# A change to a kernel

A Trainium2 kernel in raw Bass. Each change is traced through the code before it is run; then its result is given, and at the end why.

## The inputs

From the reference program:

~~~python
D_MODEL = 1024
BATCH = 1
SEQ = 512
DEPTH = 1
DEC_BATCH = 1
DEC_SEQ = 2048
PAST_LEN = 128
N_MEM = 256
BRANCH_W = 512
N_BRANCH = 3
EPS = 1e-6
GLA_HEADS = 4
GLA_DK = 64
GLA_DV = 128
GLA_RANK = 16
GLA_TAU = 16.0
GLA_CHUNK = 64
GLA_Q = GLA_HEADS * GLA_DK
GLA_V = GLA_HEADS * GLA_DV
DIFF_HEADS = 4
DIFF_HD = 64
DIFF_DV = 2 * DIFF_HD
DIFF_QK = DIFF_HEADS * 2 * DIFF_HD
DIFF_V = DIFF_HEADS * DIFF_DV
Q_BLOCK = 128
CROSS_HEADS = 4
CROSS_HD = 128
CROSS_Q = CROSS_HEADS * CROSS_HD
SPLITS = (GLA_Q, GLA_Q, GLA_V, 2 * GLA_RANK, BRANCH_W,
          DIFF_QK, DIFF_QK, DIFF_V, BRANCH_W,
          CROSS_Q, BRANCH_W, N_BRANCH * D_MODEL)
IN_COLS = GLA_Q * 2 + GLA_V + 2 * GLA_RANK + BRANCH_W + DIFF_QK * 2 + DIFF_V + BRANCH_W + CROSS_Q + BRANCH_W + N_BRANCH * D_MODEL
kernel_name = "hybrid_gla_diffattn_memxattn_encoder"
_drawn_inputs = setup_inputs
def setup_inputs(seed: int = 0) -> dict:
    key = jax.random.key(seed)
    ks = jax.random.split(key, 17)
    f32 = jnp.float32
    nrm = lambda k, s: jax.random.normal(k, s, f32)
    return {
        "x_prompt": nrm(ks[0], (BATCH, SEQ, D_MODEL)),
        "x_sample": nrm(ks[1], (DEC_BATCH, DEC_SEQ, D_MODEL)),
        "mem_prompt": nrm(ks[2], (BATCH, N_MEM, D_MODEL)),
        "mem_sample": nrm(ks[3], (DEC_BATCH, N_MEM, D_MODEL)),
        "norm_g": 1.0 + 0.02 * nrm(ks[4], (DEPTH, D_MODEL)),
        "w_in": nrm(ks[5], (DEPTH, D_MODEL, IN_COLS)) * D_MODEL ** -0.5,
        "gla_gate_w2": nrm(ks[6], (DEPTH, 2, GLA_RANK, GLA_Q)) * GLA_RANK ** -0.5,
        "gla_gate_b": 0.1 * nrm(ks[7], (DEPTH, 2, GLA_Q)),
        "gla_norm_g": 1.0 + 0.02 * nrm(ks[8], (DEPTH, GLA_DV)),
        "diff_lambda": 0.1 * nrm(ks[9], (DEPTH, 4, DIFF_HD)),
        "diff_norm_g": 1.0 + 0.02 * nrm(ks[10], (DEPTH, DIFF_DV)),
        "mem_norm_g": 1.0 + 0.02 * nrm(ks[11], (DEPTH, D_MODEL)),
        "w_mem_kv": nrm(ks[12], (DEPTH, D_MODEL, 2 * CROSS_Q)) * D_MODEL ** -0.5,
        "w_branch": nrm(ks[13], (DEPTH, N_BRANCH, BRANCH_W, D_MODEL)) * BRANCH_W ** -0.5,
        "w_out": nrm(ks[14], (DEPTH, D_MODEL, D_MODEL)) * D_MODEL ** -0.5,
        "final_norm_g": 1.0 + 0.02 * nrm(ks[15], (D_MODEL,)),
    }
def setup_inputs(seed=0):
    import zlib
    import numpy as np
    out = dict(_drawn_inputs(seed))
    spreads = {}
    factors = {'norm_g': 3.57,
     'gla_gate_b': 4.502,
     'gla_norm_g': 8.0,
     'diff_lambda': 8.0,
     'diff_norm_g': 8.0,
     'mem_norm_g': 8.0,
     'final_norm_g': 2.859}
    for name, (base, spread) in spreads.items():
        noise = np.random.default_rng([zlib.crc32(name.encode()), seed]).standard_normal(out[name].shape)
        drawn = base * np.exp(spread * noise) if base else spread * noise
        out[name] = __import__('jax').numpy.asarray(drawn.astype(out[name].dtype))
    for name, factor in factors.items():
        out[name] = (out[name] * factor).astype(out[name].dtype)
    return out
~~~

## The kernel

This version passes the check below. Parts that the changes do not touch are left out, as marked.

~~~python
import concourse.bass as bass
from concourse import mybir
from contextlib import ExitStack
import numpy as np
FP32 = mybir.dt.float32
FP32R = mybir.dt.float32r
I32 = mybir.dt.int32
ALU = mybir.AluOpType
ACT = mybir.ActivationFunctionType
AXX = mybir.AxisListType.X
P = 128
D = 1024
KT = D // P
SEQS = (512, 2048)
TOK = sum(SEQS)
# ... lines 16 to 18 left out
CH = 512
EPS = 1e-6
LAMBDA_INIT = 0.2
H = 4
GK = 64
GV = 128
RANK = 16
TAU = 16.0
W = 512
N_FEAT = 16
# ... lines 29 to 32 left out
LEVELS = (64, 32, 16, 8, 4, 2, 1)
class Mem:
    def __init__(self, nc, ctx, phase):
        self.nc, self.ctx, self.phase = nc, ctx, phase
        self.allocated = []
    def sb(self, name, shape, dtype=FP32):
        return self.ctx.enter_context(self.nc.sbuf_tensor(f"{self.phase}_{name}", shape, dtype))
    def ps(self, name, shape):
        return self.ctx.enter_context(self.nc.psum_tensor(f"{self.phase}_{name}", shape, FP32))
    def sem(self, name):
        s = self.nc.alloc_semaphore(f"{self.phase}_{name}")
        self.allocated.append(s)
        return s
# ... lines 46 to 51 left out
    def sems(self, name, n):
        return [self.sem(f"{name}{i}") for i in range(n)]
# ... lines 54 to 57 left out
class Chain:
    def __init__(self, engine, semaphore, base=0):
        self.engine, self.semaphore, self.base, self.n = engine, semaphore, base, 0
# ... lines 61 to 68 left out
    for _ in range(3):
# ... lines 70 to 76 left out
def phase_norm(nc, x_all, gains, ident_dram, hT_hi, hT_lo):
    with ExitStack() as ctx:
        m = Mem(nc, ctx, "norm")
        B = 2
# ... lines 81 to 84 left out
        ident = m.sb("ident", [P, P])
# ... lines 86 to 99 left out
        block = m.block()
# ... lines 101 to 104 left out
        def _(sp):
            sp.dma_start(gain[:, :, :], gains).then_inc(consts_in, 16)
            sp.dma_start(ident[:, :], ident_dram).then_inc(consts_in, 16)
            with sp.Fori(0, n) as i:
                for b in range(B):
                    sp.wait_ge(normed, i * B)
                    sp.dma_start(x[:, b, :], rows(x_all, i * (B * P) + b * P, P)).then_inc(x_in[b], 16)
# ... lines 112 to 131 left out
        def _(dve):
            dve.wait_ge(consts_in, 32)
            for g, (i0, i1) in enumerate(((0, n_x), (n_x, n))):
                with dve.Fori(i0, i1) as i:
                    for b in range(B):
# ... lines 137 to 145 left out
                        for j in range(2):
                            half = slice(4 * j, 4 * j + 4)
# ... lines 148 to 151 left out
        def _(pe):
            pe.wait_ge(consts_in, 32)
            with pe.Fori(0, n) as i:
                for b in range(B):
                    pe.wait_ge(normed, i * B + (b + 1))
                    pe.wait_ge(lo_ready, i * B)
                    for k in range(KT):
                        done = pe.transpose(tp[:, b, k // 4, (k % 4) * P:(k % 4 + 1) * P], xn[:, b, k * P:(k + 1) * P], ident[:, :])
                    done.then_inc(transposed, 1)
def phase_project(nc, name, hT_hi, hT_lo, first_token, n_chunks, w_stream, n_stream, w_narrow, w_values, featT, narrowT, values):
    with ExitStack() as ctx:
        m = Mem(nc, ctx, name)
        NV, NN = len(w_values), len(w_narrow)
        SLOTS, BANKS, TT, COLS = 2, 4, CH // P, W // P
# ... lines 166 to 181 left out
        stored = m.sems("stored", SLOTS)
        block = m.block()
        def resident_piece(u):
# ... lines 185 to 187 left out
            cols = slice(c * P, (c + 1) * P)
# ... lines 189 to 195 left out
        def _(sp):
# ... lines 197 to 200 left out
            with sp.Fori(0, n_chunks) as c:
                sp.wait_ge(unit_done, c * per)
                for k in range(KT):
                    cols = bass.ds(c * CH + first_token, CH)
# ... lines 205 to 223 left out
        def _(pool):
            for u in range(n_split):
                _, hi, lo = resident_piece(u)
                pool.wait_ge(hi_split, u + 1)
                pool.tensor_tensor(lo, raw[:, u % SLOTS], hi, ALU.subtract).then_inc(lo_split, 1)
            with pool.Fori(0, n_chunks) as c:
                with pool.Fori(0, n_stream // SLOTS) as i:
                    for s in range(SLOTS):
                        pool.wait_ge(hi_split, c * n_stream + i * SLOTS + (n_split + s + 1))
                        pool.tensor_tensor(w_lo[:, s], raw[:, raw_slot[s]], w_hi[:, s], ALU.subtract).then_inc(lo_split, 1)
        @block.tensor
        def _(pe):
            with pe.Fori(0, n_chunks) as c:
                for u in range(n_resident):
# ... lines 238 to 242 left out
                    for k in range(KT):
# ... lines 244 to 247 left out
                        else:
                            v, t = divmod(u - NN, TT)
                            tok = slice(t * P, (t + 1) * P)
# ... lines 251 to 263 left out
        def _(act):
            act.preload_act_table(ACT.Exp)
            with act.Fori(0, n_chunks) as c:
                for u in range(n_resident):
# ... lines 268 to 277 left out
                    act.dma_start(dst, out[:, s]).then_inc(stored[s], 16)
                with act.Fori(0, n_stream // BANKS) as i:
                    for b in range(BANKS):
# ... lines 281 to 283 left out
                        act.wait_ge(stored[s], c * (16 * out_per[s]) + i * (16 * BANKS // SLOTS) + 16 * (out_before[s] + b // SLOTS))
                        act.activation(out[:, s], acc[:, (n_resident + b) % BANKS], ACT.Copy).then_inc(evacuated, 1)
                        act.wait_ge(evacuated, unit)
                        dst = featT[bass.ds(i * BANKS + b, 1), :, bass.ds(c * CH, CH)].rearrange("o p t -> p (o t)")
                        act.dma_start(dst, out[:, s]).then_inc(stored[s], 16)
            for s in range(SLOTS):
                act.wait_ge(stored[s], n_chunks * 16 * out_per[s])
def phase_decay(nc, narrowT, w2, L_hi, L_lo):
    with ExitStack() as ctx:
        m = Mem(nc, ctx, "decay")
        B, N2 = 4, 2 * H * GK
        K = 2 * RANK + 1
# ... lines 296 to 302 left out
        glr_in = m.sems("glr_in", B)
# ... lines 304 to 308 left out
        stored = m.sems("stored", B)
        block = m.block()
        n = TOK // P // B
        @block.sync
        def _(sp):
            sp.dma_start(weights[:, :], w2).then_inc(weights_in, 16)
            with sp.Fori(0, n) as i:
                for b in range(B):
                    sp.wait_ge(logits_ready, i * B)
                    sp.dma_start(glr[0:K - 1, b], narrowT[0:K - 1, bass.ds(i * (B * P) + b * P, P)]).then_inc(glr_in[b], 16)
                for b in range(B):
                    dst = bass.ds(i * (B * P) + b * P, P)
                    sp.wait_ge(lo_ready, i * B + (b + 1))
                    sp.dma_start(L_hi[dst, :], hi[:, b].bitcast(FP32)).then_inc(stored[b], 16)
                    sp.dma_start(L_lo[dst, :], lo[:, b].bitcast(FP32)).then_inc(stored[b], 16)
            for b in range(B):
                sp.wait_ge(stored[b], n * 32)
        @block.tensor
        def _(pe):
            pe.wait_ge(weights_in, 16)
            pe.wait_ge(ones_ready, 1)
            with pe.Fori(0, n) as i:
                for b in range(B):
                    pe.wait_ge(glr_in[b], i * 16 + 16)
                    pe.wait_ge(L_ready, i * B)
                    pe.matmul(logits[:, b], glr[:, b], weights[:, :], start=True, stop=True).then_inc(logits_ready, 1)
        @block.scalar
        def _(act):
            act.preload_act_table_set("natural_log_exp_and_others")
            with act.Fori(0, n) as i:
                for b in range(B):
                    step = Chain(act, act_steps, i * (3 * B) + 3 * b)
                    act.wait_ge(logits_ready, i * B + (b + 1))
                    step(act.activation(mag[:, b], logits[:, b], ACT.Abs))
                    step(act.activation(expo[:, b], mag[:, b], ACT.Exp, scale=-1.0))
                    act.wait_ge(L_ready, i * B)
                    step(act.activation(log[:, b], expo[:, b], ACT.Ln, bias=1.0))
        @block.vector
        def _(dve):
            dve.memset(glr[K - 1:K, :, :], 1.0).then_inc(ones_ready, 1)
            with dve.Fori(0, n) as i:
                for b in range(B):
                    dve.wait_ge(act_steps, i * (3 * B) + (3 * b + 3))
                    dve.wait_ge(stored[b], i * 32)
                    dve.scalar_tensor_tensor(L[:, b], logits[:, b], 0.0, log[:, b], ALU.min, ALU.subtract).then_inc(L_ready, 1)
                    dve.wait_ge(L_ready, i * B + (b + 1))
                    dve.tensor_copy(hi[:, b], L[:, b]).then_inc(hi_ready, 1)
                    dve.wait_ge(hi_ready, i * B + (b + 1))
                    dve.tensor_tensor(lo[:, b], L[:, b], hi[:, b], ALU.subtract).then_inc(lo_ready, 1)
N_TYPES = len(LEVELS) + 2
LAST, INTER = 0, N_TYPES - 1
def gla_matrices():
    sums = np.zeros((2, P, N_TYPES, P), np.float32)
    pairs = np.zeros((2, len(LEVELS), P, P), np.int32)
    s, x = np.meshgrid(np.arange(P), np.arange(P), indexing="ij")
    sums[0, :, LAST], sums[0, :, INTER] = s > x, s <= x
    for n, half in enumerate(LEVELS):
        block, odd = x // half, (x // half) % 2 == 1
        sums[0, :, 1 + n] = np.where(odd, (block * half <= s) & (s <= x), (x < s) & (s < (block + 1) * half))
        pairs[0, n] = odd & (s // half == block - 1)
    sums[1] = sums[0, ::-1, :, ::-1]
    pairs[1] = pairs[0, :, ::-1, ::-1]
    picked = np.zeros((P, 2, len(LEVELS), P // 2), np.int32)
    for d in range(2):
        for n, half in enumerate(LEVELS):
            picked[:, d, n] = pairs[d, n].reshape(P, P // (2 * half), 2, half)[:, :, 1 - d].reshape(P, P // 2)
    return np.ascontiguousarray(sums.transpose(1, 0, 2, 3)), picked
def queries(ap, n, d):
    half = LEVELS[n]
    if len(ap.shape) == 2:
        return ap.rearrange("p (n two m) -> p n two m", two=2, m=half)[:, :, 1 - d, :]
    return ap.rearrange("p h (n two m) -> p h n two m", two=2, m=half)[:, :, :, 1 - d, :]
def phase_gla_forward(nc, featT, L_hi_dram, L_lo_dram, v_dram, sums_dram, picked_dram, diag_dram, ident_dram,
                      o_dram, qb_dram, kb_dram, decb_dram):
    with ExitStack() as ctx:
        m = Mem(nc, ctx, "glaf")
        S, PAIRS, NL = 2, H // 2, len(LEVELS)
        GROUP = 3
        LG = 4
        qk = m.sb("qk", [P, S, 4, P])
        L_hi, L_lo = (m.sb(f"L_{s}", [P, S, 2, PAIRS, P], FP32R) for s in ("hi", "lo"))
        v = m.sb("v", [P, S, H, GV])
        sums_raw = m.sb("sums_raw", [P, 2, N_TYPES * P])
        sums = m.sb("sums", [P, 2, N_TYPES * P], FP32R)
        picked = m.sb("picked", [P, 2, NL, P // 2], I32)
# ... lines 394 to 420 stand in the diff
        o_ready = m.sem("o_ready")
# ... lines 422 to 588 stand in the diff
        S, PAIRS = 2, H // 2
        qb = m.sb("qb", [P, S, PAIRS, P])
        kb = m.sb("kb", [P, S, PAIRS, P])
        dec = m.sb("dec", [P, S, PAIRS])
        v = m.sb("v", [P, S, H, GV])
        o = m.sb("o", [P, S, H * GV])
        total = m.sb("total", [P, H, GV])
        sq = m.sb("sq", [P, H, GV])
        normed_o = m.sb("normed_o", [P, S, H, GV])
        gain = m.sb("gain", [P, GV])
        ident = m.sb("ident", [P, P])
        stat = m.sb("stat", [P, 4, H])
        state = m.sb("state", [P, PAIRS, GV])
        out = m.sb("out", [P, S, H, P])
        o_ps = m.ps("o_ps", [P, S, 2, 512])
        d_ps = m.ps("d_ps", [P, S, 512])
        t_ps = m.ps("t_ps", [P, S, H, P])
        consts_in = m.sem("consts_in")
        tile_in = m.sems("tile_in", S)
        loads_started = m.sem("loads_started")
        o_done = m.sem("o_done")
        delta_done = m.sem("delta_done")
        cleared = m.sem("cleared")
        state_ready = m.sem("state_ready")
        steps = m.sem("steps")
        normed = m.sem("normed")
        turned = m.sem("turned")
        copied = m.sem("copied")
        stored = m.sems("stored", S)
        block = m.block()
        STEPS = 4 + RSQRT_STEPS
        GROUPS = [(0, SEQS[0] // P, 0), (SEQS[0] // P, TOK // P, SEQS[0])]
        def groups(engine, body):
            for group, (j0, j1, first) in enumerate(GROUPS):
                with engine.Fori(0, (j1 - j0) // S) as i:
                    for b in range(S):
                        t0 = engine.snap((first + (j1 - j0 - 1 - b) * P) - i * (S * P))
                        body(i * S + (j0 + b), i + j0 // S, b, group, t0)
        @block.sync
        def _(sp):
            sp.dma_start(gain[:, :], gain_dram).then_inc(consts_in, 16)
            sp.dma_start(ident[:, :], ident_dram).then_inc(consts_in, 16)
            def load(n, i, b, group, t0):
                sp.wait_ge(normed, i * S)
                sp.wait_ge(state_ready, i * S)
                sp.sem_inc(loads_started, 1)
                tok = bass.ds(t0, P)
                sp.dma_start(qb[:, b].rearrange("p a t -> p (a t)"), qb_dram[tok, :]).then_inc(tile_in[b], 16)
                sp.dma_start(kb[:, b].rearrange("p a t -> p (a t)"), kb_dram[tok, :]).then_inc(tile_in[b], 16)
                sp.dma_start(dec[:, b], decb_dram[tok, :]).then_inc(tile_in[b], 16)
                sp.dma_start(v[:, b].rearrange("p h v -> p (h v)"), v_dram[tok, :]).then_inc(tile_in[b], 16)
                sp.dma_start(o[:, b], o_dram[tok, :]).then_inc(tile_in[b], 16)
            groups(sp, load)
        @block.tensor
        def _(pe):
            pe.wait_ge(consts_in, 32)
            def tile(n, i, b, group, t0):
                pe.wait_ge(tile_in[b], i * 80 + 80)
                pe.wait_ge(cleared, group + 1)
                pe.wait_ge(state_ready, n)
                pe.wait_ge(normed, i * S)
                for h in range(H):
                    r = slice(GK * (h % 2), GK * (h % 2 + 1))
                    done = pe.matmul(o_ps[:, b, h % 2, h // 2 * GV:(h // 2 + 1) * GV], qb[r, b, h // 2], state[r, h // 2], start=True, stop=True)
                done.then_inc(o_done, 1)
# ... lines 654 to 656 left out
                done.then_inc(delta_done, 1)
# ... lines 658 to 661 left out
                done.then_inc(turned, 1)
            groups(pe, tile)
        @block.vector
        def _(dve):
            dve.wait_ge(consts_in, 32)
            dve.tensor_scalar(gain[:, :], gain[:, :], GK ** -0.5, None, ALU.mult).then_inc(steps, 1)
            def tile(n, i, b, group, t0):
                dve.wait_ge(o_done, n + 1)
                dve.wait_ge(delta_done, n + 1)
                for a in range(PAIRS):
                    done = dve.scalar_tensor_tensor(state[:, a], state[:, a], dec[:, b, a:a + 1], d_ps[:, b, a * GV:(a + 1) * GV], ALU.mult, ALU.add)
                done.then_inc(state_ready, 1)
# ... lines 674 to 682 left out
                dve.wait_ge(turned, i * S)
# ... lines 684 to 686 left out
            for group, (j0, j1, first) in enumerate(GROUPS):
                if group:
                    dve.wait_ge(o_done, j0)
                    dve.wait_ge(state_ready, j0)
                dve.memset(state[:, :, :], 0.0).then_inc(cleared, 1)
                dve.wait_ge(cleared, group + 1)
# ... lines 693 to 696 left out
        def _(act):
            act.preload_act_table(ACT.Exp)
            def tile(n, i, b, group, t0):
                act.wait_ge(turned, n + 1)
                act.wait_ge(stored[b], i * 16)
                act.activation(out[:, b].rearrange("p h t -> p (h t)"), t_ps[:, b].rearrange("p h t -> p (h t)"), ACT.Copy).then_inc(copied, 1)
                act.wait_ge(copied, n + 1)
                act.dma_start(oT[0:H, :, bass.ds(t0, P)].rearrange("h p t -> p h t"), out[:, b]).then_inc(stored[b], 16)
            groups(act, tile)
            for b in range(S):
                act.wait_ge(stored[b], TOK // P // S * 16)
def phase_diff(nc, name, featT, v_dram, first, T, alibi_dram, slopes_dram, lambda_dram, ident_dram, o_dram):
    with ExitStack() as ctx:
        m = Mem(nc, ctx, name)
        S, HD, G, LAG = 2, 64, 4, 5
        nq, half = T // P, min(T, 1024)
# ... lines 713 to 732 left out
        ident = m.sb("ident", [P, P])
        stat = m.sb("stat", [P, S, 10])
        MAX, NEG_MAX, SUM, RATIO = 0, 4, 6, 8
# ... lines 736 to 739 left out
        t_ps = m.ps("t_ps", [P, 2, G * P])
        oT_ps = m.ps("oT_ps", [P, G * P])
        o_ps = m.ps("o_ps", [P, G, P])
        consts_in = m.sem("consts_in")
        cleared = m.sem("cleared")
        k_in, k_hi_ready, k_ready = (m.sem(f"k_{s}") for s in ("in", "hi_ready", "ready"))
        v_in, v_hi_ready, v_ready = (m.sem(f"v_{s}") for s in ("in", "hi_ready", "ready"))
# ... lines 747 to 759 left out
        turned = m.sem("turned")
# ... lines 761 to 767 left out
        stored = m.sems("stored", 2)
        sp_passed, act_passed, dve_passed, pool_passed = (m.sem(f"{e}_passed") for e in ("sp", "act", "dve", "pool"))
# ... lines 770 to 772 left out
        block = m.block()
        class Unit:
            def __init__(self, c, u):
# ... lines 776 to 790 left out
        def turns(engine, body):
            with engine.Fori(0, BODIES) as c:
                for u in range(U):
                    body(Unit(c, u), True)
            for u in range(LAG):
                body(Unit(BODIES, u), False)
        def slot(u, c):
# ... lines 798 to 832 left out
        def _(pool):
# ... lines 834 to 844 left out
            def turn(u, has_scores):
# ... lines 846 to 857 left out
        def _(pe):
# ... lines 859 to 864 left out
            def scores(u, b):
                i, cols = keys(b)
# ... lines 867 to 899 left out
            def turn(u, has_scores):
# ... lines 901 to 918 left out
        def _(act):
# ... lines 920 to 930 left out
            def exponentials(u, b):
                i, cols = keys(b)
                s, h = (u.old_slot, u.old_h) if i else (u.slot, u.h)
                act.wait_ge(max_ready, u.n * 2 + (1 - i))
                act.sem_inc(act_passed, 1)
                act.activation(p[:, s, i, cols], p[:, s, i, cols], ACT.Exp, bias=stat[:, s, NEG_MAX + i:NEG_MAX + i + 1],
                               scale=one(slopes, h + 1)[:, 1:2], accum_out=parts[:, s, i, b % halves:b % halves + 1]).then_inc(p_ready, 1)
# ... lines 938 to 1081 left out
def phase_cross(nc, featT, kT_dram, v_dram, ident_dram, o_dram):
    with ExitStack() as ctx:
        m = Mem(nc, ctx, "cross")
        S, HD = 2, P
# ... lines 1086 to 1093 left out
        ident = m.sb("ident", [P, P])
# ... lines 1095 to 1097 left out
        t_ps = m.ps("t_ps", [P, 2, 2, 512])
        o_ps = m.ps("o_ps", [P, S, H, HD])
# ... lines 1100 to 1106 left out
        turned = m.sem("turned")
# ... lines 1108 to 1110 left out
        stored = m.sems("stored", S)
        block = m.block()
        GROUPS = [(g, j0 // S, j1 // S) for g, (j0, j1) in enumerate([(0, SEQS[0] // P), (SEQS[0] // P, TOK // P)])]
# ... lines 1114 to 1119 left out
        def _(sp):
            sp.dma_start(ident[:, :], ident_dram).then_inc(consts_in, 16)
            for g in range(2):
                rows_of = slice(g * N_MEM, (g + 1) * N_MEM)
                sp.dma_start(kT[:, g], kT_dram[:, :, rows_of].rearrange("h p s -> p h s")).then_inc(consts_in, 16)
                sp.dma_start(v[:, g], v_dram[rows_of, :].rearrange("(n p) v -> p n v", p=P)).then_inc(consts_in, 16)
            def load(n, i, b, g):
                sp.wait_ge(scores_done, i * S)
                sp.dma_start(q[:, b], featT[CQ_BLOCK:CQ_BLOCK + H, :, bass.ds(n * P, P)].rearrange("h p t -> p h t")).then_inc(q_in[b], 16)
            tiles(sp, load)
# ... lines 1130 to 1187 left out
def phase_heads(nc, diff_o, cross_o, gains_dram, ident_dram, oT):
    with ExitStack() as ctx:
        m = Mem(nc, ctx, "heads")
        S, NO = 2, 2
# ... lines 1192 to 1194 left out
        ident = m.sb("ident", [P, P])
        stat = m.sb("stat", [P, 4, H])
        out = m.sb("out", [P, S, NO, H * P])
        t_ps = m.ps("t_ps", [P, S, NO, H * P])
# ... lines 1199 to 1202 left out
        turned = m.sem("turned")
        copied = m.sem("copied")
        stored = m.sems("stored", S)
        block = m.block()
# ... lines 1207 to 1209 left out
        def _(sp):
            sp.dma_start(gain[:, :], gains_dram).then_inc(consts_in, 16)
            sp.dma_start(ident[:, :], ident_dram).then_inc(consts_in, 16)
            for g, (t0, t1) in enumerate(((0, SEQS[0]), (SEQS[0], TOK))):
                heads = diff_o[g][2 * CH:, :].rearrange("(h t) v -> t h v", h=H)
                with sp.Fori(0, (t1 - t0) // P // S) as i:
                    for b in range(S):
                        sp.wait_ge(turned, i * S + t0 // P)
                        sp.dma_start(o[:, b, 0], heads[bass.ds(i * (S * P) + b * P, P)]).then_inc(o_in[b], 16)
                        sp.dma_start(o[:, b, 1].rearrange("p h v -> p (h v)"), cross_o[bass.ds(i * (S * P) + (b * P + t0), P), :]).then_inc(o_in[b], 16)
# ... lines 1220 to 1262 left out
def phase_merge(nc, x_all, hT_hi, hT_lo, oT, w_z, w_gb, w_o, final_gain, ident_dram, y):
    with ExitStack() as ctx:
        m = Mem(nc, ctx, "merge")
        S, NZ, NG, NO, NB, WT = 2, 12, 24, KT, 3, W // P
# ... lines 1267 to 1281 left out
        ident = m.sb("ident", [P, P])
# ... lines 1283 to 1299 left out
        turned = m.sem("turned")
# ... lines 1301 to 1303 left out
        block = m.block()
# ... lines 1305 to 1356 left out
        def split_hi(act, c, n, s, kt, free=True):
# ... lines 1358 to 1407 left out
        def _(pool):
            def low(c, n, s, kt):
                pool.wait_ge(hi_split, c * UNITS + n + 1)
                pool.tensor_tensor(w_lo[:, s, 0:kt], raw[:, s, 0:kt], w_hi[:, s, 0:kt], ALU.subtract).then_inc(lo_split, 1)
            with pool.Fori(0, NC) as c:
                for first, count, kt in ((0, NZ, KT), (NZ, NG, RAW), (COMB, NO, KT)):
                    with pool.Fori(0, count // S) as i:
                        for s in range(S):
                            low(c, i * S + (first + s), s, kt)
# ... lines 1417 to 1516 left out
    featT, glrT = scratch("featT", N_FEAT, P, TOK), scratch("glrT", P, TOK)
    memkT, mem_v = scratch("memkT", H, P, MEM), scratch("mem_v", MEM, W)
    gla_v, diff_v = scratch("gla_v", TOK, W), scratch("diff_v", TOK, W)
    L_hi, L_lo = scratch("L_hi", TOK, W), scratch("L_lo", TOK, W)
# ... lines 1521 to 1552 left out
    sums, picked = gla_matrices()
# ... lines 1554 to 1591 left out
~~~

## The check

Each version is built for the chip and then run in the instruction-level simulator with its race detector on. The run must end, and the outputs must be finite and agree with the reference within bounds. A version can fail by a data race, a semaphore race, a deadlock, NaN or inf, wrong values, a read of memory that it has not written, or a refusal by the build. The simulator fills memory that was never written with NaN and refuses most reads of bytes that still belong to an earlier tile.

## Change 1, to the kernel above

~~~diff
--- before.py
+++ after.py
@@ -394,27 +394,27 @@
         diag = m.sb("diag", [P, P])
         ident = m.sb("ident", [P, P])
         X = m.sb("X", [P, 2, PAIRS, N_TYPES, P])
-        Q = m.sb("Q", [P, 2, PAIRS, N_TYPES - 1, P])
-        K = m.sb("K", [P, 2, PAIRS, N_TYPES - 1, P])
+        Q = m.sb("Q", [P, S, 2, PAIRS, N_TYPES - 1, P])
+        K = m.sb("K", [P, S, 2, PAIRS, N_TYPES - 1, P])
         k_tok = m.sb("k_tok", [P, 2, PAIRS, P])
-        att = m.sb("att", [P, 2, PAIRS, P])
+        att = m.sb("att", [P, S, 2, PAIRS, P])
         o = m.sb("o", [P, S, H * GV])
         state = m.sb("state", [P, PAIRS, GV])
-        z_ps = m.ps("z_ps", [P, 3, 512])
-        att_ps = m.ps("att_ps", [P, 2, LG, PAIRS, P // 2])
-        o_ps = m.ps("o_ps", [P, 2, 512])
-        td_ps = m.ps("td_ps", [P, 2, PAIRS, P])
-        t_ps, d_ps = td_ps[:, 0], td_ps[:, 1]
+        dec = m.sb("dec", [P, S, 2, PAIRS])
+        z_ps = m.ps("z_ps", [P, 2, 512])
+        att_ps = m.ps("att_ps", [P, 2, 2, LG, PAIRS, P // 2])
+        otd_ps = m.ps("otd_ps", [P, 2, 2, PAIRS, P])
+        o_ps, d_ps, t_ps = otd_ps[:, :, 0], otd_ps[:, 0, 1], otd_ps[:, 1, 1]
         consts_in = m.sem("consts_in")
-        loads_started = m.sem("loads_started")
         sums_ready = m.sem("sums_ready")
         qk_in, L_in, v_in = (m.sems(n, S) for n in ("qk_in", "L_in", "v_in"))
         z_done = m.sem("z_done")
         x_ready = m.sem("x_ready")
-        mixed = m.sem("mixed")
+        dec_ready = m.sem("dec_ready")
+        q_mixed = m.sem("q_mixed")
+        k_mixed = m.sem("k_mixed")
         pairs_done = m.sem("pairs_done")
         picked_done = m.sem("picked_done")
-        picks_started = m.sem("picks_started")
         turned = m.sem("turned")
         k_ready = m.sem("k_ready")
         o_done = m.sem("o_done")
@@ -422,167 +422,273 @@
         delta_done = m.sem("delta_done")
         state_ready = m.sem("state_ready")
         cleared = m.sem("cleared")
-        stored = m.sems("stored", S)
-        back_stored = m.sem("back_stored")
-        dec = m.sb("dec", [P, PAIRS])
-        dec_ready = m.sem("dec_ready")
+        stored, qb_stored, dec_stored = (m.sems(n, S) for n in ("stored", "qb_stored", "dec_stored"))
+        kb_stored = m.sem("kb_stored")
+        sp_passed, dve_passed, pool_passed = (m.sem(f"{e}_passed") for e in ("sp", "dve", "pool"))
         block = m.block()
-        Z, NGR = 2 * PAIRS, -(-NL // LG)
-        PG, PK = 1 + 2 * NGR, 1 + 2 * NL
-        TILES = [(0, SEQS[0] // P), (SEQS[0] // P, TOK // P)]
+        N, Z, ZU = TOK // P, 2 * PAIRS, 2 * PAIRS * (N_TYPES // GROUP)
+        E, PICKED0, X0 = 1 + 2 * NL, 4, 1
+        GROUPS = ((0, 1, 2), (3, 4, 5, 6), (7, 8, 9, 10), (11, 12, 13, 14))
+        NG = len(GROUPS)
+        second = SEQS[0] // P
+        class Tile:
+            def __init__(self, i, c):
+                self.n, self.b, self.turn = i * S + c, c % S, i + c // S
+        def turns(engine, body, first_too=True):
+            body(Tile(0, 0), Tile(0, 1), None, False)
+            for i0, i1 in ((0, second // S - 1), (second // S - 1, second // S), (second // S, N // S - 1)):
+                with engine.Fori(i0, i1) as i:
+                    for c in (1, 2):
+                        body(Tile(i, c), Tile(i, c + 1), Tile(i, c - 1), i1 == second // S and c == 2)
+            body(Tile(0, N - 1), None, Tile(0, N - 2), False)
+        def place(e):
+            g = next(g for g, events in enumerate(GROUPS) if e in events)
+            return g % 2, (e + 1 if g == 0 else e - GROUPS[g][0])
         @block.sync
         def _(sp):
             for dst, src in ((sums_raw, sums_dram), (picked, picked_dram), (diag, diag_dram), (ident, ident_dram)):
                 sp.dma_start(dst[tuple(slice(None) for _ in dst.shape)], src).then_inc(consts_in, 16)
-            with sp.Fori(0, TOK // P // S) as i:
-                for b in range(S):
-                    sp.wait_ge(delta_done, i * S)
-                    sp.sem_inc(loads_started, 1)
-                    tok = bass.ds(i * (S * P) + b * P, P)
-                    sp.dma_start(L_hi[:, b].rearrange("p d a c -> p (d a c)").bitcast(FP32), L_hi_dram[tok, :]).then_inc(L_in[b], 16)
-                    sp.dma_start(L_lo[:, b].rearrange("p d a c -> p (d a c)").bitcast(FP32), L_lo_dram[tok, :]).then_inc(L_in[b], 16)
-                    sp.dma_start(qk[:, b], featT[0:4, :, tok].rearrange("n p t -> p n t")).then_inc(qk_in[b], 16)
-                    sp.dma_start(v[:, b].rearrange("p h v -> p (h v)"), v_dram[tok, :]).then_inc(v_in[b], 16)
+            def load(t, free):
+                tok = bass.ds(t.n * P, P)
+                if free:
+                    sp.wait_ge(z_done, (t.n - 1) * ZU)
+                    sp.sem_inc(sp_passed, 1)
+                sp.dma_start(L_hi[:, t.b].rearrange("p d a c -> p (d a c)").bitcast(FP32), L_hi_dram[tok, :]).then_inc(L_in[t.b], 16)
+                sp.dma_start(L_lo[:, t.b].rearrange("p d a c -> p (d a c)").bitcast(FP32), L_lo_dram[tok, :]).then_inc(L_in[t.b], 16)
+                if free:
+                    sp.wait_ge(pairs_done, (t.n - 2) * NG + 3)
+                    sp.sem_inc(sp_passed, 1)
+                sp.dma_start(qk[:, t.b], featT[0:4, :, tok].rearrange("n p t -> p n t")).then_inc(qk_in[t.b], 16)
+                if free:
+                    sp.wait_ge(delta_done, t.n - 1)
+                    sp.sem_inc(sp_passed, 1)
+                sp.dma_start(v[:, t.b].rearrange("p h v -> p (h v)"), v_dram[tok, :]).then_inc(v_in[t.b], 16)
+            for c in range(S):
+                load(Tile(0, c), False)
+            with sp.Fori(0, N // S - 1) as i:
+                for c in range(S):
+                    load(Tile(i, S + c), True)
         @block.tensor
         def _(pe):
             pe.wait_ge(consts_in, 64)
             pe.wait_ge(sums_ready, 1)
-            def tile(j, i, b, group):
-                pe.wait_ge(L_in[b], i * 32 + 32)
-                for d in range(2):
-                    for a in range(PAIRS):
-                        pe.wait_ge(x_ready, j * Z + (d * PAIRS + a))
-                        for g in range(N_TYPES // GROUP):
-                            cols = slice(g * GROUP * P, (g + 1) * GROUP * P)
-                            for n, half in enumerate((L_hi, L_lo)):
-                                done = pe.matmul(z_ps[:, g, 0:GROUP * P], half[:, b, d, a], sums[:, d, cols],
-                                                 start=n == 0, stop=n == 1)
-                        done.then_inc(z_done, 1)
-                pe.wait_ge(qk_in[b], i * 16 + 16)
-                pe.wait_ge(picked_done, j * PK)
+            def decay_sums(t, k):
+                d, a, c = k // (ZU // 2), k // 3 % PAIRS, k % 3
+                if k == 0:
+                    pe.wait_ge(L_in[t.b], t.turn * 32 + 32)
+                pe.wait_ge(x_ready, t.n * ZU + (k - 1 + X0))
+                for n, half in enumerate((L_hi, L_lo)):
+                    done = pe.matmul(z_ps[:, k % 2, 0:GROUP * P], half[:, t.b, d, a], sums[:, d, c * GROUP * P:(c + 1) * GROUP * P],
+                                     start=n == 0, stop=n == 1)
+                done.then_inc(z_done, 1)
+            def pairs(t, e):
+                bank, slot = place(e)
+                if e == 0:
+                    pe.wait_ge(qk_in[t.b], t.turn * 16 + 16)
+                if e in (1, 1 + NL):
+                    pe.wait_ge(q_mixed, t.n * Z + (PAIRS if e == 1 else Z))
+                    pe.wait_ge(k_mixed, t.n * Z + (PAIRS if e == 1 else Z))
+                for n, events in enumerate(GROUPS):
+                    if e == events[0]:
+                        pe.wait_ge(picked_done, t.n * E + (PICKED0 + (GROUPS[n - 2][-1] + 1 - (E if n < 2 else 0))))
                 for h in range(H):
                     r = slice(GK * (h % 2), GK * (h % 2 + 1))
-                    done = pe.matmul(att_ps[:, h % 2, h // 2].rearrange("p a t -> p (a t)"),
-                                     qk[r, b, PAIRS + h // 2], qk[r, b, h // 2], start=True, stop=True)
-                done.then_inc(pairs_done, 1)
-                for d in range(2):
-                    pe.wait_ge(mixed, j * Z + (d + 1) * PAIRS)
-                    for g in range(NGR):
-                        pe.wait_ge(picked_done, j * PK + (1 + d * NL + LG * g))
-                        for n in range(LG * g, min(LG * g + LG, NL)):
-                            for h in range(H):
-                                r = slice(GK * (h % 2), GK * (h % 2 + 1))
-                                done = pe.matmul(att_ps[:, h % 2, n % LG, h // 2], K[r, d, h // 2, 1 + n],
-                                                 queries(Q[r, d, h // 2, n], n, d), start=True, stop=True)
-                        done.then_inc(pairs_done, 1)
-                    pe.wait_ge(k_ready, j * 2 + d)
-                    pe.wait_ge(state_ready, j)
-                    for a in range(PAIRS):
-                        done = pe.transpose(t_ps[:, a], K[:, d, a, LAST], ident[:, :])
-                    done.then_inc(turned, 1)
-                pe.wait_ge(v_in[b], i * 16 + 16)
-                pe.wait_ge(picked_done, j * PK + PK)
+                    if e == 0:
+                        done = pe.matmul(att_ps[:, bank, h % 2, 0:PAIRS].rearrange("p l a t -> p l (a t)")[:, h // 2],
+                                         qk[r, t.b, PAIRS + h // 2], qk[r, t.b, h // 2], start=True, stop=True)
+                    else:
+                        d, n = divmod(e - 1, NL)
+                        done = pe.matmul(att_ps[:, bank, h % 2, slot, h // 2], K[r, t.b, d, h // 2, 1 + n],
+                                         queries(Q[r, t.b, d, h // 2, n], n, d), start=True, stop=True)
+                if any(e == events[-1] for events in GROUPS):
+                    done.then_inc(pairs_done, 1)
+            def turn_keys(t, d):
+                pe.wait_ge(k_ready, t.n * 2 + d)
+                pe.wait_ge(o_ready, t.n)
+                for a in range(PAIRS):
+                    done = pe.transpose(t_ps[:, a], K[:, t.b, d, a, LAST], ident[:, :])
+                done.then_inc(turned, 1)
+            def output(t, group):
+                pe.wait_ge(v_in[t.b], t.turn * 16 + 16)
+                pe.wait_ge(picked_done, t.n * E + (E + PICKED0))
                 pe.wait_ge(cleared, group + 1)
-                pe.wait_ge(state_ready, j)
-                pe.wait_ge(o_ready, j)
+                pe.wait_ge(state_ready, t.n)
+                pe.wait_ge(o_ready, t.n)
+                pe.wait_ge(k_ready, t.n * 2 + 2)
                 for h in range(H):
                     r = slice(GK * (h % 2), GK * (h % 2 + 1))
-                    cols = slice(h // 2 * GV, (h // 2 + 1) * GV)
-                    pe.matmul(o_ps[:, h % 2, cols], att[:, h % 2, h // 2], v[:, b, h], start=True, stop=False)
-                    done = pe.matmul(o_ps[:, h % 2, cols], Q[r, 0, h // 2, INTER - 1], state[r, h // 2], start=False, stop=True)
+                    pe.matmul(o_ps[:, h % 2, h // 2], att[:, t.b, h % 2, h // 2], v[:, t.b, h], start=True, stop=False)
+                    done = pe.matmul(o_ps[:, h % 2, h // 2], Q[r, t.b, 0, h // 2, INTER - 1], state[r, h // 2], start=False, stop=True)
                 done.then_inc(o_done, 1)
-                pe.wait_ge(k_ready, j * 2 + 2)
                 for h in range(H):
                     r = slice(GK * (h % 2), GK * (h % 2 + 1))
-                    done = pe.matmul(d_ps[r, h // 2], k_tok[:, 0, h // 2, r], v[:, b, h], start=True, stop=True)
+                    done = pe.matmul(d_ps[r, h // 2], k_tok[:, 0, h // 2, r], v[:, t.b, h], start=True, stop=True)
                 done.then_inc(delta_done, 1)
-            for group, (j0, j1) in enumerate(TILES):
-                with pe.Fori(j0 // S, j1 // S) as i:
-                    for b in range(S):
-                        j = i * S + b
-                        tile(j, i, b, group)
+            group = [0]
+            def turn(t, behind, before, new_group):
+                for e in range(E):
+                    if behind and e < ZU:
+                        decay_sums(behind, e)
+                    pairs(t, e)
+                    if e == GROUPS[0][-1]:
+                        if before:
+                            output(before, group[0])
+                        group[0] += new_group
+                    if e == GROUPS[1][-1]:
+                        turn_keys(t, 0)
+                turn_keys(t, 1)
+            for k in range(ZU):
+                decay_sums(Tile(0, 0), k)
+            turns(pe, turn)
+            output(Tile(0, N - 1), 1)
         @block.scalar
         def _(act):
             act.preload_act_table(ACT.Exp)
-            with act.Fori(0, TOK // P // S) as i:
-                for b in range(S):
-                    j = i * S + b
-                    for d in range(2):
-                        for a in range(PAIRS):
-                            act.wait_ge(z_done, j * Z + (d * PAIRS + a + 1))
-                            if d == 0 and a == 0:
-                                act.wait_ge(mixed, j * Z)
-                                act.wait_ge(state_ready, j)
-                            if d == 1 and a == 0:
-                                act.wait_ge(back_stored, j * 48)
-                            act.activation(X[:, d, a].rearrange("p (g t) x -> p g (t x)", g=3), z_ps[:, :, 0:GROUP * P], ACT.Exp,
-                                           scale=1.0 / TAU).then_inc(x_ready, 1)
-                    act.wait_ge(x_ready, j * Z + Z)
-                    act.activation(dec[:, :], X[:, 1, :, INTER, 0], ACT.Copy).then_inc(dec_ready, 1)
-                    for d in range(2):
-                        act.wait_ge(turned, j * 2 + (d + 1))
-                        if d == 0:
-                            act.wait_ge(delta_done, j)
-                        act.activation(k_tok[:, d].rearrange("p a s -> p (a s)"), t_ps.rearrange("p a s -> p (a s)"), ACT.Copy).then_inc(k_ready, 1)
-                    act.wait_ge(k_ready, j * 2 + 2)
-                    tok = bass.ds(i * (S * P) + b * P, P)
-                    act.dma_start(kb_dram[tok, :], k_tok[:, 1].rearrange("p a s -> p (a s)")).then_inc(back_stored, 16)
-                    act.wait_ge(mixed, j * Z + Z)
-                    act.dma_start(qb_dram[tok, :].rearrange("p (a t) -> p a t", a=PAIRS), Q[:, 1, :, INTER - 1]).then_inc(back_stored, 16)
-                    act.wait_ge(dec_ready, j + 1)
-                    act.dma_start(decb_dram[tok, :], dec[:, :]).then_inc(back_stored, 16)
-                    act.wait_ge(o_done, j + 1)
-                    act.wait_ge(stored[b], i * 16)
-                    act.activation(o[:, b].rearrange("p (a z v) -> p z a v", z=2, v=GV),
-                                   o_ps[:, :, 0:PAIRS * GV].rearrange("p z (a v) -> p z a v", v=GV), ACT.Copy).then_inc(o_ready, 1)
-                    act.wait_ge(o_ready, j + 1)
-                    act.dma_start(o_dram[tok, :], o[:, b]).then_inc(stored[b], 16)
+            act.sem_inc(x_ready, X0)
+            def exponentials(t, k):
+                d, a, c = k // (ZU // 2), k // 3 % PAIRS, k % 3
+                act.wait_ge(z_done, t.n * ZU + (k + 1))
+                if c == 0 and (not isinstance(t.n, int) or t.n):
+                    act.wait_ge(q_mixed, (t.n - 1) * Z + (k // 3 + 1))
+                    act.wait_ge(k_mixed, (t.n - 1) * Z + (k // 3 + 1))
+                    act.wait_ge(dec_ready, t.n)
+                act.activation(X[:, d, a, c * GROUP:(c + 1) * GROUP].rearrange("p t x -> p (t x)"), z_ps[:, k % 2, 0:GROUP * P], ACT.Exp,
+                               scale=1.0 / TAU).then_inc(x_ready, 1)
+            def whole_decays(t):
+                act.wait_ge(x_ready, t.n * ZU + (ZU + X0))
+                if not isinstance(t.n, int) or t.n >= S:
+                    act.wait_ge(state_ready, t.n - 1)
+                act.wait_ge(dec_stored[t.b], t.turn * 16)
+                act.activation(dec[:, t.b, 0], X[:, 0, :, INTER, P - 1], ACT.Copy)
+                act.activation(dec[:, t.b, 1], X[:, 1, :, INTER, 0], ACT.Copy).then_inc(dec_ready, 1)
+            def store_backward(t):
+                act.wait_ge(q_mixed, t.n * Z + Z)
+                tok = bass.ds(t.n * P, P)
+                act.dma_start(qb_dram[tok, :].rearrange("p (a t) -> p a t", a=PAIRS), Q[:, t.b, 1, :, INTER - 1]).then_inc(qb_stored[t.b], 16)
+                act.wait_ge(dec_ready, t.n + 1)
+                act.dma_start(decb_dram[tok, :], dec[:, t.b, 1]).then_inc(dec_stored[t.b], 16)
+            def take_keys(t, d):
+                act.wait_ge(turned, t.n * 2 + (d + 1))
+                if d == 0:
+                    act.wait_ge(delta_done, t.n)
+                else:
+                    act.wait_ge(kb_stored, t.n * 16)
+                act.activation(k_tok[:, d].rearrange("p a s -> p (a s)"), t_ps.rearrange("p a s -> p (a s)"), ACT.Copy).then_inc(k_ready, 1)
+            def store_keys(t):
+                act.wait_ge(k_ready, t.n * 2 + 2)
+                act.dma_start(kb_dram[bass.ds(t.n * P, P), :], k_tok[:, 1].rearrange("p a s -> p (a s)")).then_inc(kb_stored, 16)
+            def output(t):
+                act.wait_ge(o_done, t.n + 1)
+                act.wait_ge(state_ready, t.n + 1)
+                act.wait_ge(stored[t.b], t.turn * 16)
+                act.activation(o[:, t.b].rearrange("p (a z v) -> p z a v", z=2, v=GV), o_ps, ACT.Copy).then_inc(o_ready, 1)
+                act.wait_ge(o_ready, t.n + 1)
+                act.dma_start(o_dram[bass.ds(t.n * P, P), :], o[:, t.b]).then_inc(stored[t.b], 16)
+            def turn(t, behind, before, new_group):
+                def exponentials_behind(part):
+                    for k in range(3 * part, 3 * part + 3):
+                        if behind:
+                            exponentials(behind, k)
+                store_backward(t)
+                exponentials_behind(0)
+                if before:
+                    output(before)
+                exponentials_behind(1)
+                take_keys(t, 0)
+                exponentials_behind(2)
+                exponentials_behind(3)
+                if behind:
+                    whole_decays(behind)
+                take_keys(t, 1)
+                store_keys(t)
+            for k in range(ZU):
+                exponentials(Tile(0, 0), k)
+            whole_decays(Tile(0, 0))
+            turns(act, turn)
+            output(Tile(0, N - 1))
+            act.wait_ge(kb_stored, N * 16)
             for b in range(S):
-                act.wait_ge(stored[b], TOK // P // S * 16)
-            act.wait_ge(back_stored, TOK // P * 48)
+                for s in (stored, qb_stored, dec_stored):
+                    act.wait_ge(s[b], N // S * 16)
+        def mix_waits(engine, t, k):
+            engine.wait_ge(x_ready, t.n * ZU + (3 * k + 3 + X0))
+            if k == 0:
+                engine.wait_ge(qk_in[t.b], t.turn * 16 + 16)
+                if not isinstance(t.n, int) or t.n >= S:
+                    engine.wait_ge(o_done, t.n - 1)
+        @block.gpsimd
+        def _(pool):
+            def mix(t, k):
+                d, a = divmod(k, PAIRS)
+                mix_waits(pool, t, k)
+                pool.sem_inc(pool_passed, 1)
+                pool.tensor_tensor(K[:, t.b, d, a], X[:, d, a, 0:N_TYPES - 1],
+                                   qk[:, t.b, PAIRS + a].unsqueeze(1).broadcast_to([P, N_TYPES - 1, P]), ALU.mult).then_inc(k_mixed, 1)
+            def turn(t, behind, before, new_group):
+                if behind:
+                    for k in range(Z):
+                        mix(behind, k)
+            for k in range(Z):
+                mix(Tile(0, 0), k)
+            turns(pool, turn)
         @block.vector
         def _(dve):
             dve.wait_ge(consts_in, 64)
             dve.tensor_copy(sums[:, :, :], sums_raw[:, :, :]).then_inc(sums_ready, 1)
-            for group, (j0, j1) in enumerate(TILES):
-                if group:
-                    dve.wait_ge(o_done, j0)
-                    dve.wait_ge(state_ready, j0)
-                dve.memset(state[:, :, :], 0.0).then_inc(cleared, 1)
-                dve.wait_ge(cleared, group + 1)
-                with dve.Fori(j0 // S, j1 // S) as i:
-                    for b in range(S):
-                        j = i * S + b
-                        dve.wait_ge(qk_in[b], i * 16 + 16)
-                        dve.wait_ge(o_done, j)
-                        for d in range(2):
-                            for a in range(PAIRS):
-                                if d == 1 and a == 0:
-                                    dve.wait_ge(back_stored, j * 48)
-                                dve.wait_ge(x_ready, j * Z + (d * PAIRS + a + 1))
-                                shape = [P, N_TYPES - 1, P]
-                                dve.tensor_tensor(K[:, d, a], X[:, d, a, 0:N_TYPES - 1],
-                                                  qk[:, b, PAIRS + a].unsqueeze(1).broadcast_to(shape), ALU.mult)
-                                dve.tensor_tensor(Q[:, d, a], X[:, d, a, 1:N_TYPES],
-                                                  qk[:, b, a].unsqueeze(1).broadcast_to(shape), ALU.mult).then_inc(mixed, 1)
-                            if d == 0:
-                                dve.wait_ge(pairs_done, j * PG + 1)
-                                dve.tensor_tensor(att[:, :, :, :], att_ps[:, :, 0:PAIRS].rearrange("p z l a t -> p z l (a t)"),
-                                                  diag[:, :].unsqueeze(1).unsqueeze(1).broadcast_to([P, 2, PAIRS, P]), ALU.mult).then_inc(picked_done, 1)
-                            for n in range(NL):
-                                dve.wait_ge(picked_done, j * PK + (1 + d * NL + n))
-                                dve.wait_ge(pairs_done, j * PG + (1 + d * NGR + n // LG + 1))
-                                dve.sem_inc(picks_started, 1)
-                                half = LEVELS[n]
-                                shape = [P, H, P // 2 // half, half]
-                                dve.copy_predicated(queries(att[:, :, :, :].rearrange("p z a t -> p (z a) t"), n, d),
-                                                    picked[:, d, n].rearrange("p (n m) -> p n m", m=half).unsqueeze(1).broadcast_to(shape),
-                                                    att_ps[:, :, n % LG].rearrange("p z a (n m) -> p z a n m", m=half)).then_inc(picked_done, 1)
-                        dve.wait_ge(delta_done, j + 1)
-                        dve.wait_ge(o_done, j + 1)
-                        for a in range(PAIRS):
-                            done = dve.scalar_tensor_tensor(state[:, a], state[:, a], X[:, 0, a, INTER, P - 1:P], d_ps[:, a], ALU.mult, ALU.add)
-                        done.then_inc(state_ready, 1)
+            dve.sem_inc(picked_done, PICKED0)
+            dve.memset(state[:, :, :], 0.0).then_inc(cleared, 1)
+            def mix(t, k):
+                d, a = divmod(k, PAIRS)
+                mix_waits(dve, t, k)
+                if k == PAIRS:
+                    dve.wait_ge(qb_stored[t.b], t.turn * 16)
+                dve.sem_inc(dve_passed, 1)
+                dve.tensor_tensor(Q[:, t.b, d, a], X[:, d, a, 1:N_TYPES],
+                                  qk[:, t.b, a].unsqueeze(1).broadcast_to([P, N_TYPES - 1, P]), ALU.mult).then_inc(q_mixed, 1)
+            def take_diagonal(t):
+                dve.wait_ge(pairs_done, t.n * NG + 1)
+                if not isinstance(t.n, int) or t.n >= S:
+                    dve.wait_ge(o_done, t.n - 1)
+                dve.sem_inc(dve_passed, 1)
+                dve.tensor_tensor(att[:, t.b], att_ps[:, 0, :, 0:PAIRS].rearrange("p z l a t -> p z l (a t)"),
+                                  diag[:, :].unsqueeze(1).unsqueeze(1).broadcast_to([P, 2, PAIRS, P]), ALU.mult).then_inc(picked_done, 1)
+            def pick(t, e):
+                d, n = divmod(e - 1, NL)
+                bank, slot = place(e)
+                dve.wait_ge(picked_done, t.n * E + (e + PICKED0))
+                dve.wait_ge(pairs_done, t.n * NG + (1 + next(g for g in range(NG) if e in GROUPS[g])))
+                dve.sem_inc(dve_passed, 1)
+                half = LEVELS[n]
+                dve.copy_predicated(queries(att[:, t.b].rearrange("p z a t -> p (z a) t"), n, d),
+                                    picked[:, d, n].rearrange("p (n m) -> p n m", m=half).unsqueeze(1).broadcast_to([P, H, P // 2 // half, half]),
+                                    att_ps[:, bank, :, slot].rearrange("p z a (n m) -> p z a n m", m=half)).then_inc(picked_done, 1)
+            def advance(t, new_group):
+                dve.wait_ge(delta_done, t.n + 1)
+                dve.wait_ge(o_done, t.n + 1)
+                dve.wait_ge(dec_ready, t.n + 1)
+                dve.wait_ge(state_ready, t.n)
+                for a in range(PAIRS):
+                    done = dve.scalar_tensor_tensor(state[:, a], state[:, a], dec[:, t.b, 0, a:a + 1], d_ps[:, a], ALU.mult, ALU.add)
+                done.then_inc(state_ready, 1)
+                if new_group:
+                    dve.wait_ge(state_ready, t.n + 1)
+                    dve.memset(state[:, :, :], 0.0).then_inc(cleared, 1)
+            def turn(t, behind, before, new_group):
+                def mix_behind(k):
+                    if behind:
+                        mix(behind, k)
+                take_diagonal(t)
+                for n, events in enumerate(GROUPS):
+                    for e in events:
+                        if e:
+                            pick(t, e)
+                    if n == 0 and before:
+                        advance(before, new_group)
+                    mix_behind(n)
+            for k in range(Z):
+                mix(Tile(0, 0), k)
+            turns(dve, turn)
+            advance(Tile(0, N - 1), False)
 def phase_gla_backward(nc, v_dram, o_dram, qb_dram, kb_dram, decb_dram, gain_dram, ident_dram, oT):
     with ExitStack() as ctx:
         m = Mem(nc, ctx, "glab")
~~~

### Trace

1. Hunks in diff order.
 - Buffers: `Q`, `K`, `att` gain an S axis; `dec` becomes `[P, S, 2, PAIRS]`.
 - PSUM: `z_ps` shrinks to 2 banks, `att_ps` gains a bank axis, `otd_ps` holds o, d and t.
 - Semaphores: `mixed` splits into `q_mixed` and `k_mixed`; `back_stored` splits into `qb_stored`, `dec_stored`, `kb_stored`; `*_passed` counters are new.
 - Schedule: `Tile`, `turns`, `place`, `GROUPS`; SP loads with three separate waits.
 - PE: `decay_sums` of the next tile interleaved with `pairs`, and the previous tile's `output`.
 - ACT: exponentials in four parts of three.
 - Pool: new, computes `K`. DVE: computes `Q`, diagonal, picks, `advance`.

2. Constants: N=20, Z=4, ZU=4·3=12, E=15, NG=4, second=4. `turns` gives tile 0; then i=0: 1,2; i=1: 3,4; i=2..8: 5..18; then 19. `new_group` is set only for loop (1,2), c=2, which is tile 4 with before=3. Every tile occurs once. `Tile(i,3)` has b=1, turn i+1, so n=2·turn+b holds.

3. Space. PSUM: `z_ps` 2 banks; `att_ps` is 2·2 blocks of 4·2·64=512 fp32, so 4 banks; `otd_ps` is 2 blocks of 2·2·128=512, so 2 banks. The sum is 8, exactly the banks there are. SBUF: `Q` and `K` 32768 B each, `X` 18432, `sums` and `sums_raw` 9216 each, and the rest near 30 KB. That is about 133 KB, far below the limit.

4. z slots. `pe.wait_ge(x_ready, t.n * ZU + (k - 1 + X0))` is m for global unit m=12n+k. `x_ready` starts at 1 through `act.sem_inc(x_ready, X0)`, so m-1 exponentials, units 0..m-2, are finished. Bank k%2 was last used by m-2, and 12 is even, so parity carries across tiles. The first wait is 0, not negative.

5. Can X be overwritten early? Part k//3 of tile n waits for `q_mixed` and `k_mixed` at (n-1)·4+k//3+1 and `dec_ready` at n. These are all three readers of `X[:, d, a]`. For tile 0 the int test skips the waits, and nothing earlier reads X.

6. att banks. `place`: event 0 takes slots 0:2, events 1,2 take 2,3, later groups 0..3. PE's wait at group starts, net of PICKED0=4: group 0 needs 15n-4 picks, the previous tile's events 0..10 (last use of bank 0); group 1 needs 15n (previous group 3); group 2 needs 15n+3; group 3 needs 15n+7. Each count names exactly the previous user of that bank. DVE reads a group only after `pairs_done` for the whole group, so PE is then writing the other bank.

7. Shared banks of `otd_ps`: does PE ever write where ACT or DVE reads? Bank 0 holds o[0] and d, bank 1 holds o[1] and t.
 - ACT's `output` reads both banks after `act.wait_ge(state_ready, t.n + 1)`, so the d read by DVE and the d matmuls are over.
 - PE's `turn_keys` has `pe.wait_ge(o_ready, t.n)`, behind ACT's read of o, and `k_ready` 2n+d, behind the earlier t read.
 - PE's `output` waits for `state_ready` n (d read), `o_ready` n (o read), `k_ready` 2n+2 (t read).
 - DVE's `advance` waits for `o_done` and `delta_done`; the transposes that may run meanwhile are in bank 1.
 All pairings carry a wait, which the Trainium skill's PSUM page requires per bank and quadrant.

8. Written bits. Each o column group is start then accumulate back to back; the next start clears bits of the bank but not data, and d's starts come after all o groups in that bank have finished. No transpose falls between the two halves of an o group. Row halves: z=h%2 pairs each 64-row half with its own bank, in `pairs` and in `output`.

9. Reuse of `Q`, `K`, `att` by tile n. `mix_waits` at k==0 and `take_diagonal` wait for `o_done` n-1, tile n-2's output. PE issued tile n-2's pairs and both `turn_keys` before that output, and the PSUM page has matmuls complete in program order. The DMA reader of `Q[:, b, 1]` is covered at `if k == PAIRS:` by `qb_stored` at turn·16. For n=0,1 the skip is correct.

10. `dec`: rewritten for tile n after `state_ready` n-1 (advance of n-2) and `dec_stored` at turn·16. Only the second copy increments `dec_ready`, but ScalarE is a strict FIFO, so the first copy precedes it. `k_tok[:, 0]` waits for `delta_done` n, and `k_tok[:, 1]` for `kb_stored` 16n. `o[b]` waits for `stored` at turn·16.

11. Loads of tile n: L after `z_done` 12(n-1), tile n-2's last sum. qk after `pairs_done` 4(n-2)+3: group 2 contains event 8, which waits for both mixed counts at Z, so Pool, DVE and PE are finished with qk. v after `delta_done` n-1. Each load semaphore therefore has no new increment before the old waiters have passed. Store semaphores have one transfer in flight each.

12. Deadlock, middle turn n=6. PE needs L of tile 7 at e=0; SP reaches it after v of tile 6, which needs `delta_done` 5, produced in turn 5. PE does sums 0..2 (exponential 0 needs nothing later), group 0, then output of tile 5: picks of 5 finished, `k_ready` 12 from turn 5. DVE does diagonal, picks 1,2, advance 5 (`dec_ready` 6 earlier). ACT does part 0, then output 5 (`o_done` and `state_ready` 6 available), then part 1. PE's sum 6 needs exponential 4, in part 1; then `turn_keys(6,0)` needs `o_ready` 6, done. ACT takes keys, then parts 2 and 3. Event 11 needs picks through 6, which DVE does before `mix_behind(1)`. `whole_decays(7)` needs `state_ready` 6. `turn_keys(6,1)` closes the turn. No cycle appears.

13. Ends. Turn 0: `before` is None, and waits on `delta_done` and `o_ready` are 0. Turn 19: `behind` is None, then output and advance of 19. Final waits are 320 for `kb_stored` and 160 for the others, equal to the stores made.

14. Group reset. DVE's `advance(3)` waits for `state_ready` 4 before the memset; PE has finished reading state by `o_done` 4. `group[0]` rises after output(3), so output(4) waits for `cleared` 2.

15. Operand legality. Pool's `tensor_tensor` reads only SBUF (`X`, `qk`) and writes `K`, as GpSimd must; inputs begin at partition 0. `o_ps` is p z a v, matching the rearranged `o`. Source and mask of `copy_predicated` keep their shapes. `K[..., 1 + n]` and `Q[..., n]` both hold type 1+n. Whether the expression type accepts `t.n - 1` rests on the builder; related subtraction occurs in the backward phase.

16. Weighing. No unordered access, short count or cycle was found. The riskiest new access is ACT's read of `o_ps` beside `d_ps` and `t_ps`; it is closed by `act.wait_ge(state_ready, t.n + 1)` together with PE's `pe.wait_ge(o_ready, t.n)`. The forecast is that the version passes.

Verdict before the run: it passes the check (chance of passing: 87 in 100).

### Result

The version passed the check.

## Why change 1 passed

A near version failed with a data race:

~~~text
RaceCondition: Single-core race (core 0)
WRITE(glaf_qk) without proper synchronization with prior op READ(glaf_qk) which is Pool instruction #105, but this WRITE is only synchronized with Pool instructions through #104. The current op is SDMA packets on HWDGE queue of SP (qSPDynamicHW) engines 0,1,2,3,4,5,6,7,8,9,10,11,12,13,14,15 (#294 on engine 0).
Prior Instruction I-3935 :  PL TensorTensor out=[dt.float32@glaf_K_set+2048:[[8192, 128], [1, 1024]]] in=[dt.float32@glaf_X_set+2304:[[4608, 128], [1, 1024]], dt.float32@glaf_qk_set+256:[[1024, 128], [0, 8], [1, 128]]] op=AluOpType.mult  update:S[glaf_k_mixed]++1
[cut]
~~~

From that version to this one (the hunks that bear on the fault; 5 others are left out):

~~~diff
--- before.py
+++ after.py
@@ -457,5 +457,5 @@
                 sp.dma_start(L_lo[:, t.b].rearrange("p d a c -> p (d a c)").bitcast(FP32), L_lo_dram[tok, :]).then_inc(L_in[t.b], 16)
                 if free:
-                    sp.wait_ge(pairs_done, (t.n - 2) * NG + 1)
+                    sp.wait_ge(pairs_done, (t.n - 2) * NG + 3)
                     sp.sem_inc(sp_passed, 1)
                 sp.dma_start(qk[:, t.b], featT[0:4, :, tok].rearrange("n p t -> p n t")).then_inc(qk_in[t.b], 16)
~~~

The easiest place to break is SP's reload of `qk`. Slot `t.b` was read for tile n-2 by Pool, DVE and PE, and SP waits on none of the mix counters. The only link that covers all of these reads is `sp.wait_ge(pairs_done, (t.n - 2) * NG + 3)`.

The rule comes from the code: a `pairs_done` count covers only the mixes that PE waited for, itself or through another engine, before that group's increment. Event 1, in `GROUPS[0]`, waits for both mix counts at `t.n * Z + PAIRS`, which is two of four mixes. Event 8 (`1 + NL`), in `GROUPS[2]` = (7, 8, 9, 10), waits at `Z`. Count 3 therefore covers every read; PE's own read, in event 0, is earlier still.

The near version waited for `+ 1`, so of Pool's four mixes only 0 and 1 were ordered. Its message names the pair: the SP DMA write of `glaf_qk` against a Pool read. The offsets, K +2048, X +2304 and qk +256, decode as slot 0, d=1, a=0, which is mix 2. "Only synchronized with Pool instructions through #104" fits mix 1, likely #104. DVE's mixes 2 and 3 are covered even at `+ 1` in the printed code: ACT's `store_backward` waits for `q_mixed` at `t.n * Z + Z` before the next tile's exponential 0, and PE's sum 2 waits for that exponential before event 2. ACT has no such wait on `k_mixed`, so Pool's were left open.

On a chip. No chip run of this version is shown, and a pass in the simulator leaves that open.

The trace in hindsight. Step 11 decided it: "group 2 contains event 8, which waits for both mixed counts at Z" is exactly what the near version lacked. Step 16 ranked the PSUM reads as riskier, and they held.

Step 7 is false at "the transposes that may run meanwhile are in bank 1". During `advance` of tile n-1 none can run: `turn_keys` of tile n waits for `o_ready` n, which ACT posts only after `state_ready` n, and `output` of tile n-1 had already waited for `k_ready` 2n. Its conclusion stands.

Step 15 left `t.n - 1` to the builder; the pass settles that it builds.

To carry over. When a reload of a shared buffer is gated by a later engine's group counter, check which reader counts that engine had waited for by that exact group, for every reader, half by half.
